# A change to a kernel

A Trainium2 kernel in raw Bass. Each change is traced through the code before it is run; then its result is given, and at the end why.

## The inputs

From the reference program:

~~~python
D_MODEL = 1024
BATCH = 1
SEQ = 2048
DEPTH = 1
ATTN_HEADS = 8
KV_HEADS = 2
Q_PER_KV = ATTN_HEADS // KV_HEADS
HEAD_DIM = 64
D_ATTN = ATTN_HEADS * HEAD_DIM
D_KV = KV_HEADS * HEAD_DIM
WINDOW = 128
BLOCK = 128
NUM_BUCKETS = 32
MAX_DISTANCE = 128
D_SSM = 512
SSM_GROUP = 16
N_SSM_GROUPS = D_SSM // SSM_GROUP
SSM_STATE = 64
N_DIRS = 2
N_BRANCHES = 2
EPS = 1e-6
NEG_INF = -1e30
D_IN = D_ATTN + 2 * D_KV + D_ATTN + 2 * D_SSM + N_BRANCHES * D_MODEL
SPLITS = (D_ATTN,
          D_ATTN + D_KV,
          D_ATTN + 2 * D_KV,
          2 * D_ATTN + 2 * D_KV,
          2 * D_ATTN + 2 * D_KV + D_SSM,
          2 * D_ATTN + 2 * D_KV + 2 * D_SSM)
D_MIX = D_MODEL
ATTN_HEADS_2 = 4
QK_NOPE_DIM = 128
QK_ROPE_DIM = 64
QK_HEAD_DIM = QK_NOPE_DIM + QK_ROPE_DIM
V_HEAD_DIM = 128
ATTN_WIDTH = ATTN_HEADS_2 * V_HEAD_DIM
Q_LORA_RANK = 256
KV_LORA_RANK = 128
ROPE_THETA = 10000.0
Q_BLOCK = 128
LRU_WIDTH = D_MIX - ATTN_WIDTH
LRU_HEADS = 4
CONV_WIDTH = 4
LRU_C = 8.0
def setup_inputs(seed=0):
    out = dict(first_inputs(seed))
    for name, value in second_inputs(seed + 1).items():
        if name != "x":
            out[name + "_2"] = value
    return out
def setup_inputs(seed=0):
    import zlib
    import numpy as np
    out = dict(_drawn_inputs(seed))
    spreads = {}
    factors = {'norm_gain': 5.748,
     'b_gate': 8.0,
     'attn_sink': 8.0,
     'ssm_a_re': 64.0,
     'ssm_a_im': 2.793,
     'ssm_log_dt': 2.903,
     'ssm_b_re': 3.746,
     'ssm_b_im': 3.616,
     'ssm_c_re': 3.399,
     'ssm_c_im': 3.391,
     'b_glu': 8.0,
     'norm1_g_2': 3.147,
     'q_a_norm_2': 7.001,
     'kv_a_norm_2': 4.613,
     'q_norm_2': 8.0,
     'k_norm_2': 8.0,
     'lru_ba_2': 28.549,
     'lru_bx_2': 20.953,
     'attn_out_norm_2': 11.848,
     'lru_out_norm_2': 11.089,
     'b_router_group_2': 17.292,
     'b_router_expert_2': 20.927,
     'conv_b_2': 2.756,
     'norm2_g_2': 4.729}
    for name, (base, spread) in spreads.items():
        noise = np.random.default_rng([zlib.crc32(name.encode()), seed]).standard_normal(out[name].shape)
        drawn = base * np.exp(spread * noise) if base else spread * noise
        out[name] = __import__('jax').numpy.asarray(drawn.astype(out[name].dtype))
    for name, factor in factors.items():
        out[name] = (out[name] * factor).astype(out[name].dtype)
    return out
~~~

## The kernel

This version passes the check below. Parts that the changes do not touch are left out, as marked.

~~~python
from contextlib import ExitStack
import numpy as np
import concourse.bass as bass
from concourse import mybir
F32 = mybir.dt.float32
I32 = mybir.dt.int32
U32 = mybir.dt.uint32
ALU = mybir.AluOpType
ACT = mybir.ActivationFunctionType
AX = mybir.AxisListType
ADD, SUB, MUL, MAX, MIN = ALU.add, ALU.subtract, ALU.mult, ALU.max, ALU.min
BYP = ALU.bypass
S, D, EPS = 2048, 1024, 1e-6
NT = S // 128
G = 32
NBLK = 63
# ... lines 17 to 23 stand in the diff
        self.nc, self.ctx = nc, ctx
        self.sems, self.count, self.value, self.emits = {}, {}, {}, False
    def sem(self, name):
        if name not in self.sems:
            self.sems[name] = self.ctx.enter_context(self.nc.semaphore("s_" + name))
        return self.sems[name]
    def inc(self, name, *event, by=1):
        self.count[name] = self.count.get(name, 0) + by
        if event:
            self.value[(name,) + event] = self.count[name]
        return self.sem(name), by
    def dma(self, name, *event):
        return self.inc(name, *event, by=16)
    def at(self, name, *event):
        if any(isinstance(x, int) and x < 0 for x in event):
            return self.sem(name), 0
        return self.sem(name), self.value[(name,) + event] if self.emits else 0
# ... lines 41 to 55 left out
        self.do, self.seen = engine, {}
    def wait_ge(self, sem, value):
        if value > self.seen.get(sem.name, 0):
            self.seen[sem.name] = value
            self.do.wait_ge(sem, value)
def build(nc, T, out):
    ctx = ExitStack()
    with ctx:
        K = Counts(nc, ctx)
        inc, dma, at, last = K.inc, K.dma, K.at, K.last
        arena = ctx.enter_context(nc.sbuf_tensor("arena", [128, 207 * 256], F32))
        pst = ctx.enter_context(nc.psum_tensor("pst", [128, 8, 512], F32))
        def reg(kb, *shape):
            o = int(round(kb * 256))
            n = 1
            for x in shape:
                n *= x
            assert o + n <= 207 * 256, (kb, shape)
            v = arena[:, o:o + n]
            if len(shape) == 2:
                v = v.rearrange("p (a b) -> p a b", a=shape[0])
            if len(shape) == 3:
                v = v.rearrange("p (a b c) -> p a b c", a=shape[0], b=shape[1])
            return v
# ... lines 80 to 82 left out
        zad = dram("zad", [NT, 128, 512])
        zsd = dram("zsd", [4, 128, S])
        sgd = dram("sgd", [16, 128, S])
# ... lines 86 to 88 left out
        pwd = dram("pwd", [G, 128, 864])
        rotd = dram("rotd", [G, 128, 1024])
        od = dram("od", [NT, 128, 512])
        rtf = dram("rtf", [8192, 2])
        def bank(i, n=512):
            return pst[:, i, 0:n]
# ... lines 95 to 103 left out
        def trs(t, pairs):
            for o, i in pairs:
                x = t.do.transpose(o, i, ident[0:i.shape[0], 0:i.shape[0]])
            return x
        def acopy(a, o, i, scale=None, bias=None):
            if scale is None and bias is None:
                return a.do.activation(o, i, ACT.Copy)
            return a.do.activation(o, i, ACT.Identity, bias=0.0 if bias is None else bias,
                                   scale=1.0 if scale is None else scale)
# ... lines 113 to 149 left out
        WS = [reg(128, 4096), reg(144, 4096)]
# ... lines 151 to 170 left out
        def ac_norm(a):
            for j in range(4):
# ... lines 173 to 176 left out
                for k in range(0, 8, 2):
                    a.wait_ge(*at("ld_fg", "fgains"))
                    a.wait_ge(*at("norm_pe", "hT", j, k))
                    acopy(a, hT[:, k, j * 512:(j + 1) * 512], bank(k % 4),
# ... lines 181 to 184 left out
                rsqrt(v, "norm_ve", rin[:, 4 * j:4 * j + 4], ss[:, 4 * j:4 * j + 4], 1.0 / D, 4, "rin", j)
                v.wait_ge(*at("norm_ve", "rin", j))
                for i in range(4 * j, 4 * j + 4):
                    v.do.tensor_scalar(X[:, i, :], X[:, i, :], rin[:, i:i + 1], None,
                                       MUL).then_inc(*inc("norm_ve", "xn", i))
                for k in range(1, 8, 2):
                    v.wait_ge(*at("ld_fg", "fgains"))
                    v.wait_ge(*at("norm_pe", "hT", j, k))
                    vcopy(v, hT[:, k, j * 512:(j + 1) * 512], bank(k % 4),
                          scale=fgains[:, k:k + 1]).then_inc(*inc("norm_ve", "hT", j, k))
        def te_norm(t):
            t.wait_ge(*at("const_po", "ident"))
            for j in range(4):
                t.wait_ge(*at("norm_ve", "xn", 4 * j + 3))
                for k in range(8):
                    b = k % 4
# ... lines 201 to 208 stand in the diff
            w3 = WS[0].rearrange("p (k n) -> p k n", k=8)
            t.wait_ge(*at("ld_w0", "w_u"))
            t.wait_ge(*hT_evac(3, 6))
            t.wait_ge(*hT_evac(3, 7))
            t.wait_ge(*at("norm_ac", "sq", 15))
            for n in range(16):
                hf, s = n // 8, n % 8
                b = 4 + n % 4
                t.wait_ge(*at("u_ac", "Ust", n - 4))
                mm(t, bank(b), [(hT[:, k, hf * 1024 + s:hf * 1024 + 1024:8], w3[:, k, :])
                                for k in range(8)]).then_inc(*inc("u_pe", "Ust", n))
            t.wait_ge(*at("u_ac", "Ust", 15))
            for g in range(0, G, 2):
                b = (g // 2) % 4
                t.wait_ge(*(at("u_ac", "Ug", g - 8) if g >= 8 else hT_evac(3, 4 + b)))
                trs(t, [(bank(b)[:, (2 * u + hf) * 128:(2 * u + hf + 1) * 128], Ust[:, hf, g + u, :])
                        for u in range(2) for hf in range(2)]).then_inc(*inc("u_pe", "Ug", g))
        def ac_u(a):
            for n in range(16):
                hf, s = n // 8, n % 8
# ... lines 229 to 234 stand in the diff
                      bank((g // 2) % 4)).then_inc(*inc("u_ac", "Ug", g))
        bgc = cols[:, 64:80]
        al = reg(160, 2, 64, 9)
        r8 = reg(168.5, 64)
        sgn = reg(168.75, 4)
        dcol = reg(168.875, 32)
        coef = reg(169, 2, 64)
        Uj = reg(169.5, 2, 8, 64)
        prm = reg(173.5, 24, 64)
        P_ = lambda i: prm[:, i, :]
        def sp_prm(s):
            s.do.dma_start(bgc, T["b_gatec"]).then_inc(*dma("ld_bgc", "bgc"))
            s.do.dma_start(prm[:, 0:3, :], T["ssm_p"].rearrange("p (a b) -> p a b", a=3)
                           ).then_inc(*dma("ld_prm", "prm"))
            s.do.dma_start(sgn, T["sgn"]).then_inc(*dma("ld_sgn", "sgn"))
            s.do.dma_start(dcol, T["dcol"]).then_inc(*dma("ld_sgn", "dcol"))
# ... lines 251 to 266 left out
        def ac_prm(a):
            a.wait_ge(*at("prm_ve", "angle"))
            a.do.activation(P_(11), P_(7), ACT.Sin, scale=0.5).then_inc(*inc("prm_ac", "sin2"))
            a.do.activation(P_(12), P_(7), ACT.Sin, scale=0.25).then_inc(*inc("prm_ac", "sin4"))
# ... lines 271 to 333 left out
            own(v, q).tensor_copy(su, sn).then_inc(*inc(q))
            for j in range(11):
                tt(v, q, s1, cu, cu, MUL)
                tt(v, q, s2, su, su, MUL)
                tt(v, q, s3, s1, s2, ADD)
                ts(v, q, s3, s3, -0.5, 1.5, MUL, ADD)
                co, so = (cu, su) if j < 3 else (Uj[:, 0, j - 3, :], Uj[:, 1, j - 3, :])
                tt(v, q, co, cu, s3, MUL)
                tt(v, q, so, su, s3, MUL, *(["turns"] if j == 10 else []))
                if j < 10:
                    tt(v, q, s3, co, so, MUL)
                    tt(v, q, s1, so, so, MUL)
                    ts(v, q, cu, s1, -2.0, 1.0, MUL, ADD)
                    ts(v, q, su, s3, 2.0, None, MUL, BYP)
        PARTS = ["g0", "g1", "g2", "g3", "zs", "za"]
        WSRC = {"za": T["w_za"], "zs": T["w_zg"][0], "g0": T["w_zg"][1], "g1": T["w_zg"][2], "g2": T["w_zg"][3],
# ... lines 350 to 356 stand in the diff
            return at("ld_wac" if k >= 2 else f"ld_w{PSLOT[k]}", "pj", k)
        def pj_free(n):
# ... lines 359 to 366 stand in the diff
            b = 5 + n % 3
            w3 = WS[PSLOT[k]].rearrange("p (k n) -> p k n", k=8)
            t.wait_ge(*pj_weights(k))
            t.wait_ge(*(pj_free(n - 3) if n >= 3 else at("u_ac", "Ust", 13 + n)))
            if PARTS[k] == "za":
                pairs = [(hT[:, c, j * 128:(j + 1) * 128], w3[:, c, :]) for c in range(8)]
            else:
                pairs = [(w3[:, c, m * 128:(m + 1) * 128], hT[:, c, u * 512:(u + 1) * 512]) for c in range(8)]
            mm(t, bank(b), pairs).then_inc(*inc("proj_pe", "tile", n))
        def ac_proj(a, n):
            k, j = n // 16, n % 16
            m, u = j // 4, j % 4
            b, o = 5 + n % 3, pj_stage(n)
            if n < 4:
                a.wait_ge(*at("u_pe", "Ug", 30))
            elif n < PRE2:
                a.wait_ge(*pj_stored(n - 4))
            else:
                if n >= PRE2 + 2:
                    a.wait_ge(*pj_stored(n - 2))
                ready_prep(a)
            a.wait_ge(*at("proj_pe", "tile", n))
            if PARTS[k][0] == "z":
                a.do.activation(o, bank(b), ACT.Tanh, scale=0.5).then_inc(*inc("proj_ac", "tile", n))
                dst = zad[j] if PARTS[k] == "za" else zsd[m][:, u * 512:(u + 1) * 512]
                ready = at("pjz_ve", "tile", n)
            else:
                gi = k * 4 + m
                a.wait_ge(*at("prm_ve", "bgc"))
                a.do.activation(o, bank(b), ACT.Tanh, scale=0.5, bias=bgc[:, gi:gi + 1]
                                ).then_inc(*inc("proj_ac", "tile", n))
                a.wait_ge(*at("proj_ac", "tile", n))
                a.do.activation(o, o, ACT.Copy, scale=0.5, bias=0.5).then_inc(*inc("proj_ac", "half", n))
                dst = sgd[gi][:, u * 512:(u + 1) * 512]
                ready = at("proj_ac", "half", n)
            if n < PRE2:
                a.wait_ge(*ready)
                a.do.dma_start(dst, o).then_inc(*dma(f"st_pg{n % 4}", "pj", n))
            if j == 1 and 1 <= k < 5:
                a.wait_ge(*at("proj_pe", "tile", 16 * k - 1))
                a.do.dma_start(WS[PSLOT[k + 1]], WSRC[PARTS[k + 1]]).then_inc(*dma("ld_wac", "pj", k + 1))
        def ve_proj(v, n):
            if n < 64:
                return
            b, o = 5 + n % 3, pj_stage(n)
            v.wait_ge(*at("proj_ac", "tile", n))
            v.do.tensor_scalar(o, o, 0.5, 0.5, MUL, ADD).then_inc(*inc("pjz_ve"))
            tt(v, "pjz_ve", o, o, bank(b), MUL, "tile", n)
        def sp_proj(s, n):
            if n < PRE2:
                return
            k, j = n // 16, n % 16
            m, u = j // 4, j % 4
            dst = zad[j] if PARTS[k] == "za" else zsd[m][:, u * 512:(u + 1) * 512]
            s.wait_ge(*at("pjz_ve", "tile", n))
            s.do.dma_start(dst, pj_stage(n)).then_inc(*dma(f"st_sg{n % 2}", "pj", n))
        BC = reg(173.5, 4, 8, 16)
        BAs = reg(175.5, 4, 256)
        CAs = reg(179.5, 4, 288)
        QAs = reg(184, 4, 288)
        tp_ = reg(188.5, 4, 144)
        Bb = small[:, 64:448].rearrange("p (r a b) -> p r a b", r=3, a=8)
        Ec, Es = reg(196, 4, 256), reg(200, 4, 256)
        etmp = reg(205, 4, 128)
        def pw_stored(e, q4):
            for k in range(4):
                e.wait_ge(*at(f"st_pw{k}", "pw", q4))
        def rot_stored(e, q2):
            for r in range(2):
# ... lines 436 to 444 stand in the diff
                pw_stored(s, q4 - 1)
                s.do.dma_start(BC.rearrange("p a b c -> p (a b c)"), T["bc"][q4]).then_inc(*dma("ld_bc", "bc", q4))
                dst = pwd[4 * q4:4 * q4 + 4]
                s.wait_ge(*at("mat_ve", "QA", q4))
                s.do.dma_start(dst[:, :, 0:256].rearrange("g p n -> p g n"), BAs).then_inc(*dma("st_pw0", "pw", q4))
                s.do.dma_start(dst[:, :, 256:544].rearrange("g p n -> p g n"), CAs).then_inc(*dma("st_pw1", "pw", q4))
                s.do.dma_start(dst[:, :, 544:832].rearrange("g p n -> p g n"), QAs).then_inc(*dma("st_pw2", "pw", q4))
                s.do.dma_start(dst[:, :, 832:864].rearrange("g p n -> p g n"),
                               Bb[:, 0, :, :].rearrange("p (g d) c -> p g (d c)", g=4)
                               ).then_inc(*dma("st_pw3", "pw", q4))
        def ve_mat(v):
            q = "mat_ve"
            v.wait_ge(*at("prm_ve", "turns"))
            for q4 in range(8):
                c8_ = slice(8 * q4, 8 * q4 + 8)
                B1, B2, C1, C2 = (BC[:, k, :, :] for k in range(4))
# ... lines 461 to 501 left out
        def po_rot(p):
            q = "rot_po"
            p.wait_ge(*at("prm_ve", "turns"))
            for q2 in range(16):
                cl = slice(4 * q2, 4 * q2 + 4)
                rot_stored(p, q2 - 1)
                own(p, q).memset(Ec[:, :, 0:1], 1.0).then_inc(*inc(q))
                own(p, q).memset(Es[:, :, 0:1], 0.0).then_inc(*inc(q))
                for j in range(8):
                    n = 1 << j
                    uc = bc(Uj[:, 0, j, cl], 2, [128, 4, n])
                    us = bc(Uj[:, 1, j, cl], 2, [128, 4, n])
                    c_, s_ = Ec[:, :, 0:n], Es[:, :, 0:n]
                    co, so = Ec[:, :, n:2 * n], Es[:, :, n:2 * n]
                    x_ = etmp[:, :, 0:n]
                    tt(p, q, x_, s_, us, MUL)
                    tt(p, q, co, c_, uc, MUL)
                    tt(p, q, co, co, x_, SUB)
                    tt(p, q, x_, s_, uc, MUL)
                    tt(p, q, so, c_, us, MUL)
                    tt(p, q, so, so, x_, ADD, *(["rot", q2] if j == 7 else []))
                dst = rotd[2 * q2:2 * q2 + 2].rearrange("g p (r n) -> r p g n", r=2)
                p.wait_ge(*at(q, "rot", q2))
                for r in range(2):
# ... lines 526 to 538 stand in the diff
                    p[:, 544:832].rearrange("p (d n) -> p d n", d=2))
        def sp_s5_load(s, g):
            i = g % 2
            if g < 2:
                ready_prep(s)
            s.wait_ge(*at("s5_pe", "y", g - 2))
            pw_stored(s, g // 4)
            s.do.dma_start(PWb[i], pwd[g]).then_inc(*dma(f"ld_lp{i}"))
            s.wait_ge(*at("s5_ve", "pad", i))
            s.do.dma_start(Bpad[i][:, :, 112:128], pwd[g][:, 832:864].rearrange("p (d c) -> p d c", d=2)
                           ).then_inc(*dma(f"ld_lp{i}", "b", g))
            s.wait_ge(*at("s5_ve", "G", g - 2))
            rot_stored(s, g // 2)
            s.do.dma_start(RTb[i].rearrange("p a b c -> p (a b c)"), rotd[g]).then_inc(*dma(f"ld_lr{i}", "rot", g))
        def te_s5_first(t, g):
            i = g % 2
            BA, CA, _ = pw_views(g)
            t.wait_ge(*at(f"ld_lp{i}", "b", g))
            t.wait_ge(*(at("s5_ve", "M", g - 1) if g else at("u_ac", "Ug", 24)))
# ... lines 558 to 563 left out
            x.then_inc(*inc("s5_pe", "M", g))
            t.wait_ge(*(at("s5_ac", "bp", g - 1) if g else at("u_ac", "Ug", 26)))
            trs(t, [(bank(1)[:, d * 128:(d + 1) * 128], BA[:, d, :]) for d in range(2)]
                ).then_inc(*inc("s5_pe", "BA", g))
# ... lines 568 to 572 left out
        def ve_s5_first(v, g):
            v.wait_ge(*at("s5_pe", "M", g))
            v.wait_ge(*at("s5_pe", "y", g - 2))
            v.wait_ge(*at("ld_sgn", "dcol"))
            v.do.scalar_tensor_tensor(out=Ms[g % 2], in0=ident, scalar=dcol[:, g:g + 1], in1=bank(0)[:, 0:128],
                                      op0=MUL, op1=ADD).then_inc(*inc("s5_ve", "M", g))
        def ac_s5_first(a, g):
            pv = bank(1)[:, 0:256].rearrange("p (d x) -> p d x", d=2)
            o = BPT[g % 2]
            if g == 0:
                ready_prep(a)
            a.wait_ge(*at("s5_pe", "BA", g))
            a.wait_ge(*at("s5_pe", "v", g - 2, 1))
            a.do.activation(o[:, :, 0:128], pv, ACT.Copy).then_inc(*inc("s5_ac"))
            a.do.activation(o[:, :, 128:192], pv[:, :, 64:128], ACT.Copy).then_inc(*inc("s5_ac"))
            a.do.activation(o[:, :, 192:256], pv[:, :, 0:64], ACT.Copy, scale=-1.0).then_inc(*inc("s5_ac", "bp", g))
        def te_s5_states(t, g):
            i = g % 2
            t.wait_ge(*at("s5_ac", "bp", g))
            for d in range(2):
                u_ = Ug[:, g, :] if d == 0 else Ug[:, g, ::-1]
                t.wait_ge(*(at("s5_ve", "v2", g - 1, d) if g else at("u_ac", "Ug", 28 + 2 * d)))
                t.do.matmul(bank(2 + d)[:, 0:256], BPT[i][:, d, 0:128], u_, start=True, stop=True)
                t.do.matmul(bank(2 + d)[:, 256:512], BPT[i][:, d, 128:256], u_, start=True, stop=True
                            ).then_inc(*inc("s5_pe", "v", g, d))
        def ve_s5_states(v, g):
            i = g % 2
            e = RTb[i]
            v.wait_ge(*at(f"ld_lr{i}", "rot", g))
            for d in range(2):
                v.wait_ge(*at("s5_pe", "v", g, d))
# ... lines 604 to 614 left out
            v.wait_ge(*at("s5_pe", "y", g - 1))
            v.wait_ge(*at("s5_ve", "G0"))
            for d in range(2):
                v.wait_ge(*at("s5_ve", "w", g, d))
                for r in range(2):
                    o = Gs[:, r, 0, 1:257] if d == 0 else Gs[:, r, 1, 255::-1]
                    v.do.tensor_tensor(o, Wst[d], e[:, r, d, :], MUL
                                       ).then_inc(*inc("s5_ve", *(["G", g] if d and r else [])))
        def te_s5_out(t, g):
            i = g % 2
            _, CA, QA = pw_views(g)
            t.wait_ge(*at("s5_ve", "M", g))
            t.wait_ge(*at("s5_ve", "G", g))
            t.wait_ge(*(at("s5_ac", "Y", g - 1) if g else at("u_ac", "Ust", 12)))
            for h in range(2):
                o = bank(4)[:, h * 128:(h + 1) * 128]
                t.do.matmul(o, Ug[:, g, h * 128:(h + 1) * 128], Ms[i], start=True, stop=False)
                for d, lo in ((0, 16), (1, 0)):
                    for r, A_ in enumerate((CA, QA)):
                        x = t.do.matmul(o, Gs[:, r, d, h * 128 + d:h * 128 + d + 128], A_[:, d, lo:lo + 128],
# ... lines 635 to 649 stand in the diff
                acc += (16 * len(PARTS) - PRE2) / (4 * G + 1)
                now = []
                while acc >= 1:
                    if n < 16 * len(PARTS):
                        now.append(n)
                        n += 1
                    acc -= 1
                made.append(now)
            made[-1] += range(n, 16 * len(PARTS))
            return made
        LATE = late_tiles()
        def te_s5(t):
            te_s5_first(t, 0)
            for n in LATE[0]:
                te_proj(t, n)
            for g in range(G):
# ... lines 666 to 668 left out
                if g + 1 < G:
# ... lines 670 to 675 left out
        def ve_s5(v):
            ve_s5_pad(v)
            ve_s5_first(v, 0)
            for n in LATE[0]:
                ve_proj(v, n)
            for g in range(G):
                ve_s5_states(v, g)
                for n in LATE[4 * g + 1]:
                    ve_proj(v, n)
                if g + 1 < G:
                    ve_s5_first(v, g + 1)
                for n in LATE[4 * g + 2] + LATE[4 * g + 3] + LATE[4 * g + 4]:
                    ve_proj(v, n)
        def ac_s5(a):
# ... lines 690 to 692 left out
            for g in range(G):
                for n in LATE[4 * g + 1]:
                    ac_proj(a, n)
                if g + 1 < G:
# ... lines 697 to 702 left out
        def sp_s5(s):
# ... lines 704 to 707 left out
            for g in range(G):
                for n in LATE[4 * g + 1] + LATE[4 * g + 2] + LATE[4 * g + 3]:
                    sp_proj(s, n)
                if g + 2 < G:
# ... lines 712 to 714 left out
        stg = [reg(164.5, 512), reg(166.5, 512)]
        yT = reg(96, 4, S)
        ssmT = reg(64, 4, S)
        bgl = cols[:, 80:88]
        def yT_evac(n):
            return at("glu_ve" if n % 2 else "glu_ac", "yT", n)
        def yT_all(e):
            e.wait_ge(*yT_evac(14))
            e.wait_ge(*yT_evac(15))
        def sp_glu(s):
            s.do.dma_start(bgl[:, 0:4], T["b_gluc"]).then_inc(*dma("ld_bgc", "bgl"))
            s.wait_ge(*at("proj_pe", "tile", 79))
            s.do.dma_start(WS[1][:, 0:2048], T["w_glu"]).then_inc(*dma("ld_w1", "w_glu"))
            for n in range(16):
                m, us = n // 4, slice(n % 4 * 512, n % 4 * 512 + 512)
                s.wait_ge(*pj_stored(64 + n))
# ... lines 731 to 744 stand in the diff
            a.wait_ge(*at("glu_ve", "bgl"))
            yT_all(a)
            for n in range(16):
                m, u = n // 4, n % 4
                a.wait_ge(*at("glu_pe", "glu", n))
# ... lines 750 to 764 stand in the diff
            yT_all(t)
            for n in range(16):
                m, u = n // 4, n % 4
                if n >= 4:
                    t.wait_ge(*at("glu_ac", "tanh", n - 4))
                elif u == 0:
                    t.wait_ge(*at("s5_ac", "Y", G - 1))
                else:
                    t.wait_ge(*pj_free(92 + u))
                mm(t, bank(4 + u), [(w3[:, k, m * 128:(m + 1) * 128], yT[:, k, u * 512:(u + 1) * 512])
# ... lines 775 to 782 stand in the diff
            v.wait_ge(*at("ld_bgc", "bgl"))
            ts(v, "glu_ve", bgl[:, 0:4], bgl[:, 0:4], 0.5, None, MUL, BYP, "bgl")
            for n in range(16):
                m, us = n // 4, slice(n % 4 * 512, n % 4 * 512 + 512)
                o = ssmT[:, m, us]
                v.wait_ge(*at("glu_ac", "tanh", n))
                v.do.tensor_scalar(o, o, 0.5, 0.5, MUL, ADD).then_inc(*inc("glu_ve"))
                yT_all(v)
                tt(v, "glu_ve", o, o, yT[:, m, us], MUL)
                v.wait_ge(*at(f"ld_z{n % 2}", "zs", n))
                tt(v, "glu_ve", o, o, stg[n % 2], MUL, "ssm", n)
        def glu_done(e):
            e.wait_ge(*at("glu_pe", "glu", 15))
            e.wait_ge(*at("glu_ve", "ssm", 15))
        qT = reg(96, 4, S)
        kT = reg(160, S)
# ... lines 799 to 804 left out
        def sp_qkv(s):
            s.wait_ge(*at("proj_pe", "tile", 95))
            s.do.dma_start(WS[0], T["w_q"]).then_inc(*dma("ld_w0", "w_q"))
            s.wait_ge(*at("glu_pe", "glu", 15))
            s.do.dma_start(WS[1][:, 0:2048], T["w_kv"]).then_inc(*dma("ld_w1", "w_kv"))
        def te_qkv(t):
            w3 = WS[0].rearrange("p (k n) -> p k n", k=8)
            t.wait_ge(*at("ld_w0", "w_q"))
            for n in range(16):
                m, u = n // 4, n % 4
                t.wait_ge(*(qkv_evac(n - 4) if n >= 4 else at("glu_ac", "tanh", 12 + u)))
                mm(t, bank(4 + u), [(w3[:, k, m * 128:(m + 1) * 128], hT[:, k, u * 512:(u + 1) * 512])
                                    for k in range(8)]).then_inc(*inc("qkv_pe", "tile", n))
            w3 = WS[1][:, 0:2048].rearrange("p (k n) -> p k n", k=8)
            t.wait_ge(*at("ld_w1", "w_kv"))
# ... lines 820 to 837 left out
        def ac_qkv(a):
            glu_done(a)
            for n in range(0, 24, 2):
                o, i, scale = qkv_out(n)
                a.wait_ge(*at("qkv_pe", "tile", n))
                acopy(a, o, i, scale=scale).then_inc(*inc("qkv_ac", "tile", n))
# ... lines 844 to 856 left out
        def sp_bias(s):
# ... lines 858 to 865 left out
            src = bass.AP(tensor=bd.tensor, offset=0, ap=[[1, 128], [512, 8], [1, 384]])
            s.do.dma_start(biasR, src).then_inc(*dma("ld_bias", "bias"))
# ... lines 868 to 881 left out
        def ac_bias(a):
            a.wait_ge(*at("bias_pe", "brow"))
            a.do.activation(brow, bank(3)[0:8, :], ACT.Copy, scale=-1.0).then_inc(*inc("bias_ac", "brow"))
            a.wait_ge(*at("qkv_pe", "tile", 23))
            for h in range(8):
                a.wait_ge(*at("bias_pe", "bias", h))
                acopy(a, bias[:, h, :], bank(h % 3)[:, 0:384]).then_inc(*inc("bias_ac", "bias", h))
# ... lines 889 to 900 left out
        def sp_mod_start(s):
            bias_and_qkv(s)
            for c in range(2):
                s.do.dma_start(MW[c], T["w_ada"][c]).then_inc(*dma(f"ld_w{c}", "mw", c))
# ... lines 905 to 931 left out
        def ve_mod(v, n):
# ... lines 933 to 939 left out
            if k == 0:
                v.wait_ge(*at(f"ld_w{c % 2}", "mw", c))
# ... lines 942 to 946 left out
        def sp_mod(s, n):
            c, k = n // 8, n % 8
            if k == 0 and 0 < c and c + 1 < 12:
                s.wait_ge(*at("mod_ve", "acc", c - 1))
                s.do.dma_start(MW[(c + 1) % 2], T["w_ada"][c + 1]).then_inc(*dma(f"ld_w{(c + 1) % 2}", "mw", c + 1))
# ... lines 952 to 1007 left out
        def sp_win(s, i):
            n = i // 8
            if i % 8 == 0:
                s.wait_ge(*pj_stored(80 + n))
                s.wait_ge(*at("win_ve", "O", n - 2))
                s.wait_ge(*at("bias_ac", "bias", 7))
                s.do.dma_start(Zb[n % 2], zad[n]).then_inc(*dma(f"ld_z{n % 2}", "za", n))
        def te_win_turn(t, i):
# ... lines 1016 to 1019 left out
            trs(t, [(bank(b)[:, u * 128:(u + 1) * 128], Pb[i % 3][:, u * 128:(u + 1) * 128]) for u in range(k1 - k0)]
                ).then_inc(*inc("win_pe", "PT", i))
        def any_win_turn(e, i):
# ... lines 1023 to 1029 left out
            else:
                acopy(e, o, x).then_inc(*inc("win_ac", "PT", i))
# ... lines 1032 to 1041 left out
        def ve_win_scale(v, n):
# ... lines 1043 to 1056 left out
            v.wait_ge(*at(f"ld_z{n % 2}", "za", n))
# ... lines 1058 to 1062 left out
        def te_win_finish(t, n):
            t.wait_ge(*at("win_ve", "O", n))
            t.wait_ge(*(at("mod_ve", "strip", n) if n < 12 else bank7_turned(n - 1)))
            trs(t, [(bank(7)[:, u * 128:(u + 1) * 128], Ob[n % 2][:, u * 128:(u + 1) * 128]) for u in range(4)]
                ).then_inc(*inc("win_pe", "OT", n))
        def any_win_finish(e, n):
# ... lines 1069 to 1072 left out
            else:
                acopy(e, o, x).then_inc(*inc("win_ac", "OT", n))
# ... lines 1075 to 1124 left out
        def gate_stored(e, d):
            for n in range(4 * d, 4 * d + 4):
                e.wait_ge(*pj_stored(n))
        def sp_br(s):
            win_done(s)
            for d in range(8):
                i = d % 2
                s.wait_ge(*at("br_pe", "ssm", d - 2, 3))
                s.do.dma_start(BW[i].rearrange("p a b -> p (a b)"), T["w_br"][d]).then_inc(*dma(f"ld_w{i}", "w_br", d))
                s.wait_ge(*at("br_ve", "sum", d - 2, 3))
                gate_stored(s, d)
                s.do.dma_start(sga[i], sgd[d]).then_inc(*dma(f"ld_sga{i}", "sg", d))
                gate_stored(s, 8 + d)
                s.do.dma_start(sgs[i], sgd[8 + d]).then_inc(*dma(f"ld_sgs{i}", "sg", d))
# ... lines 1139 to 1144 left out
        def te_br(t):
            win_done(t)
            for d in range(8):
                t.wait_ge(*at(f"ld_w{d % 2}", "w_br", d))
# ... lines 1149 to 1183 left out
        def sp_out(s):
            br_done(s)
            s.do.dma_start(fgb, T["fgb"]).then_inc(*dma("ld_fgb", "fgb"))
            for c in range(2):
                s.do.dma_start(WO[c].rearrange("p a b -> p (a b)"), T["w_out"][c]).then_inc(*dma(f"ld_w{c}", "w_out"))
# ... lines 1189 to 1194 left out
        def te_out(t):
            br_done(t)
            for i in range(NT + 2):
                if i < NT:
                    for c in range(2):
                        b = (2 * i + c) % 4
                        t.wait_ge(*at(f"ld_w{c}", "w_out"))
# ... lines 1202 to 1204 left out
                if i >= 2:
                    j = i - 2
                    t.wait_ge(*at("out_ve", "hn", j))
                    for hb in range(2):
                        b = 4 + 2 * (j % 2) + hb
                        t.wait_ge(*h1_evac(j - 2, hb))
                        trs(t, [(bank(b)[:, u * 128:(u + 1) * 128], hn[j % 2][:, (4 * hb + u) * 128:(4 * hb + u + 1) * 128])
# ... lines 1212 to 1244 left out
        def ac_out(a):
            q = "out_ac"
            br_done(a)
            for i in range(NT + 2):
# ... lines 1249 to 1251 left out
                if i >= 2:
# ... lines 1253 to 1255 left out
                    for u in range(4):
                        k = 4 + u
                        acopy(a, h1T(k)[:, j * 128:(j + 1) * 128], bank(5 + 2 * (j % 2))[:, u * 128:(u + 1) * 128],
# ... lines 1259 to 1276 left out
        def sp_lru(s):
# ... lines 1278 to 1282 left out
            for dst in (h2d, out):
                s.do.dma_start(dst[S:S + 128, :].rearrange("p (r n) -> p r n", r=4),
                               zero.unsqueeze(1).to_broadcast([128, 4, 256])).then_inc(*dma("st_pad", "pad"))
            for hd in range(2):
                s.do.dma_start(WS[hd][:, 0:2048], T["w_lx"][hd]).then_inc(*dma(f"ld_w{hd}", "w_lx", hd))
            for hd in range(4):
                s.wait_ge(*at("lru_ve", "out", hd))
                s.do.dma_start(lrd[hd], gls[hd % 2]).then_inc(*dma(f"st_lr{hd % 2}", "lr", hd))
                if hd + 2 < 4:
                    s.wait_ge(*at("lru_pe", "gl", hd, 3))
                    s.do.dma_start(WS[hd % 2][:, 0:2048], T["w_lx"][hd + 2]
                                   ).then_inc(*dma(f"ld_w{hd % 2}", "w_lx", hd + 2))
# ... lines 1295 to 1297 left out
        def te_lru_project(t, hd, u):
            w3 = WS[hd % 2][:, 0:2048].rearrange("p (k n) -> p k n", k=8)
            us = slice(u * 512, (u + 1) * 512)
            b = 2 * (u % 2)
            t.wait_ge(*at(f"ld_w{hd % 2}", "w_lx", hd))
# ... lines 1303 to 1309 left out
        def ac_lru_project(a, hd, u):
# ... lines 1311 to 1315 left out
            acopy(a, xls[hd % 2][:, 3 + u * 512:515 + u * 512], bank(b)).then_inc(*inc("lru_ac", "xl", hd, u))
# ... lines 1317 to 1319 left out
            a.do.activation(gls[hd % 2][:, us], bank(b + 1), ACT.Gelu_apprx_tanh).then_inc(*inc("lru_ac", "gl", hd, u))
# ... lines 1321 to 1487 left out
        def sp_lat(s):
            lru_done(s)
            s.do.dma_start(WS[0][:, 0:3584], T["w_lat"]).then_inc(*dma("ld_w0", "w_lat"))
        def te_lat(t):
            w3 = WS[0][:, 0:3584].rearrange("p (k n) -> p k n", k=8)
            t.wait_ge(*at("ld_w0", "w_lat"))
# ... lines 1494 to 1500 left out
            for n in range(12):
# ... lines 1502 to 1504 left out
                trs(t, [(bank(m)[:, u * 128:(u + 1) * 128], LAT[:, 4 * j + u, m * 128:(m + 1) * 128])
# ... lines 1506 to 1532 left out
        def ac_lat(a):
# ... lines 1534 to 1538 left out
            for n in range(0, 12, 2):
                o, x, scale = lat_out(n)
                a.wait_ge(*at("lat_pe", "T", n))
                acopy(a, o, x, scale=scale).then_inc(*inc(q, "T", n))
# ... lines 1543 to 1553 left out
        def ve_rope(v):
# ... lines 1555 to 1561 left out
            for dst, shift, name in ((sn_, 0.0, "sin"), (cs_, 1.5707963267948966, "cos")):
# ... lines 1563 to 1565 left out
                stt(v, q, dst, an2, -6.28125, an_, MUL, ADD)
                stt(v, q, dst, an2, -0.0019340515136718750, dst, MUL, ADD)
                stt(v, q, dst, an2, -(TWO_PI - 6.28125 - 0.0019340515136718750), dst, MUL, ADD)
                ts(v, q, dst, dst, shift, None, ADD, BYP)
                ts(v, q, dst, dst, -3.1415925, 3.1415925, MAX, MIN, name)
        def ac_rope(a):
            for dst, name in ((sn_, "sin"), (cs_, "cos")):
                a.wait_ge(*at("rope_ve", name))
                a.do.activation(dst, dst, ACT.Sin).then_inc(*inc("rope_ac", name))
# ... lines 1575 to 1632 left out
        def ac_qk_evac(a, i):
            u = i % 2
            a.wait_ge(*at("qk_pe", "kv", i, 1))
            acopy(a, V2[:, i, :], bank(3)).then_inc(*inc("qk_ac", "v", i))
            a.wait_ge(*at("qk_ve", "k", i))
            for h in range(8):
                n = 192 if h < 4 else 128
                col = 8 * (h // 4) + 4 * u + h % 4
                src = (qt if h < 4 else kt)[:, 4 * u + h % 4, :]
                a.wait_ge(*at("qk_ac", "s", 8 * i + h - 2))
                a.do.activation(junk[h % 2][:, 0:n], src, ACT.Square, accum_out=s10[:, col:col + 1]
# ... lines 1644 to 1682 left out
        def te_qk_pair(t, i):
            for u in range(2):
                t.wait_ge(*at("qk_ve", "kt", i))
                t.wait_ge(*at("qk_ve", "rT", i + u - 2))
                trs(t, [(bank(4 + u)[:, h * 128:(h + 1) * 128], qt[:, 4 * u + h, 0:128]) for h in range(4)]
                    ).then_inc(*inc("qk_pe", "qn", i + u))
                t.wait_ge(*at("qk_ac", "kn", i + u - 2))
                trs(t, [(bank(6 + u)[:, h * 128:(h + 1) * 128], kt[:, 4 * u + h, :]) for h in range(4)]
                    ).then_inc(*inc("qk_pe", "kn", i + u))
            for u in range(2):
                t.wait_ge(*at("qk_ve", "rq", i + 1))
                t.wait_ge(*at("qk_ac", "qn", i + u))
                trs(t, [(bank(4 + u)[:, c * 128:(c + 1) * 128], rq[:, u, c * 128:(c + 1) * 128]) for c in range(4)]
                    ).then_inc(*inc("qk_pe", "r", i + u))
        def ac_qk_pair(a, i):
            lru_done(a)
            a.wait_ge(*at("prm_ve", "qk_gain"))
            for u in range(2):
                tk_ = slice((i + u) * 128, (i + u + 1) * 128)
                a.wait_ge(*at("qk_pe", "qn", i + u))
                acopy(a, qn[:, :, tk_], bank(4 + u).rearrange("p (a b) -> p a b", a=4), scale=fgains[:, 19:20]
                      ).then_inc(*inc("qk_ac", "qn", i + u))
                a.wait_ge(*at("qk_pe", "kn", i + u))
                acopy(a, kn[:, :, tk_], bank(6 + u).rearrange("p (a b) -> p a b", a=4), scale=fgains[:, 20:21]
# ... lines 1707 to 1758 left out
        def te_mla_score(t, r):
# ... lines 1760 to 1762 left out
            half = slice((h % 2) * 64, (h % 2) * 64 + 64)
# ... lines 1764 to 1766 left out
            for c0 in range(0, nk, 512):
# ... lines 1768 to 1770 left out
                x = t.do.matmul(o, qr[half, h // 2, tk_], kr_[half, h // 2, c0:c1], start=False, stop=True)
# ... lines 1772 to 1792 left out
        def te_mla_turn(t, n):
# ... lines 1794 to 1797 left out
            trs(t, [(bank(b)[:, (j - j0) * 128:(j - j0 + 1) * 128], PB[r % 3][:, j * 128:(j + 1) * 128])
                    for j in range(j0, min(j0 + 4, ROWS[r][0] + 1))]).then_inc(*inc("mla_pe", "PT", n))
        def any_mla_turn(e, n):
# ... lines 1801 to 1806 left out
            else:
                acopy(e, PT2[n % 4][:, 0:k], bank(4 + n % 2)[:, 0:k]).then_inc(*inc("mla_ac", "PT", n))
# ... lines 1809 to 1898 left out
        def sp_mix(s):
            mla_done(s)
            for c in range(2):
                s.do.dma_start(WO2[c].rearrange("p a b -> p (a b)"), T["w_out2"][c]
                               ).then_inc(*dma(f"ld_w{c}", "w_out2"))
# ... lines 1904 to 1910 left out
        def te_mix(t):
            mla_done(t)
            for j in range(4):
                t.wait_ge(*at("mix_ve", "ot", 4 * j + 3))
                for m in range(4):
                    n = 4 * j + m
                    t.wait_ge(*mA_evac(n - 4))
                    trs(t, [(bank(m)[:, u * 128:(u + 1) * 128], ot[(j % 2) * 4 + u][:, m * 128:(m + 1) * 128])
# ... lines 1919 to 1944 left out
        def ac_mix(a):
            mla_done(a)
            for n in range(0, 16, 2):
                j = n // 4
                a.wait_ge(*at("mix_pe", "mA", n))
                acopy(a, mA[:, n % 4, j * 512:(j + 1) * 512], bank(n % 4), scale=fgains[:, 21 + n % 4:22 + n % 4]
# ... lines 1951 to 1971 left out
        def te_o2(t):
            mix_done(t)
            for i in range(NT + 2):
                if i < NT:
                    tk_ = slice(i * 128, (i + 1) * 128)
                    for c in range(2):
                        t.wait_ge(*at(f"ld_w{c}", "w_out2"))
# ... lines 1979 to 1981 left out
                if 1 <= i <= NT:
                    j = i - 1
                    t.wait_ge(*at("o2_ve", "xn", j))
                    for hb in range(2):
                        t.wait_ge(*at("o2_ac", "xnT", j - 1, hb))
                        trs(t, [(bank(4 + hb)[:, u * 128:(u + 1) * 128],
# ... lines 1988 to 2023 left out
        def ac_o2(a):
# ... lines 2025 to 2027 left out
            for i in range(NT + 1):
# ... lines 2029 to 2031 left out
                if i >= 1:
                    j = i - 1
                    a.wait_ge(*at("o2_pe", "lg", j - 2))
                    for hb in range(2):
                        a.wait_ge(*at("o2_pe", "xnT", j, hb))
                        for u in range(4):
                            k = 4 * hb + u
                            acopy(a, xnT[j % 2][:, k, :], bank(4 + hb)[:, u * 128:(u + 1) * 128],
# ... lines 2040 to 2101 left out
        def te_rt(t):
# ... lines 2103 to 2109 left out
            trs(t, [(bank(7)[0:1, 0:128], bcol[:, 1:2])]).then_inc(*inc("rt_pe", "bE"))
            t.wait_ge(*at("ld_idf", "idf"))
            t.wait_ge(*at("rt_ve", "bE"))
            trs(t, [(bank(7)[:, 64 * o:64 * o + 64], idf[0:64, :, o]) for o in range(2)]
# ... lines 2114 to 2208 left out
        def te_moe_turn(t, b):
            t.wait_ge(*at(f"moe_xr{b % 3}", "xr", b))
            for hb in range(2):
                t.wait_ge(*at("moe_ac", "xT", b - 1, hb))
                trs(t, [(bank(hb)[:, u * 128:(u + 1) * 128], xr[b % 3][:, (4 * hb + u) * 128:(4 * hb + u + 1) * 128])
                        for u in range(4)]).then_inc(*inc("moe_pe", "turn", b, hb))
        def ac_moe_turn(a, b):
            a.wait_ge(*at("moe_pe", "up", b - 2))
            for hb in range(2):
                a.wait_ge(*at("moe_pe", "turn", b, hb))
                for u in range(4):
                    k = 4 * hb + u
                    acopy(a, xT[b % 2][:, k, :], bank(hb)[:, u * 128:(u + 1) * 128], scale=modc[:, 24 + k:25 + k],
# ... lines 2222 to 2242 left out
        def te_moe_down(t, b):
            t.wait_ge(*at("moe_ve", "hid", b))
            t.wait_ge(*at("moe_ve", "hT", b - 1))
            trs(t, [(bank(4)[:, u * 128:(u + 1) * 128], hh[b % 2][:, u * 128:(u + 1) * 128]) for u in range(2)]
# ... lines 2247 to 2321 left out
        def tensor(t):
            te_norm(t)
            te_u(t)
            for n in range(PRE2):
                te_proj(t, n)
            te_s5(t)
            te_glu(t)
            te_qkv(t)
            te_bias(t)
            te_win(t)
            te_br(t)
            te_out(t)
            te_lru(t)
            te_lat(t)
            te_qk(t)
            te_mla(t)
            te_mix(t)
            te_o2(t)
            te_rt(t)
            guarded(t, te_moe_run)
        def vector(v):
# ... lines 2343 to 2350 stand in the diff
            ve_bias(v)
            ve_win(v)
            ve_br(v)
            ve_out(v)
            ve_lru(v)
            ve_lat(v)
            ve_rope(v)
            ve_qk(v)
            ve_mla(v)
            ve_mix(v)
            ve_o2(v)
            ve_rt(v)
            guarded(v, ve_moe_run)
# ... lines 2364 to 2370 stand in the diff
            ac_glu(a)
            ac_qkv(a)
            ac_bias(a)
            ac_win(a)
            ac_out(a)
            ac_lru(a)
            ac_lat(a)
            ac_rope(a)
            ac_qk(a)
            ac_mla(a)
            ac_mix(a)
            ac_o2(a)
            ac_rt(a)
            guarded(a, ac_moe_run)
        def gpsimd(p):
            po_const(p)
# ... lines 2387 to 2434 left out
def lay(x, norm_gain, w_in, b_gate, attn_sink, rel_bias_table, ssm_a_re, ssm_a_im, ssm_log_dt, ssm_b_re, ssm_b_im,
# ... lines 2436 to 2441 left out
        K, N = w.shape
# ... lines 2443 to 2473 left out
    ldt = np.broadcast_to(ssm_log_dt[0][:, :, None], (2, G, 64))[None]
# ... lines 2475 to 2477 left out
    o["dcol"] = np.tile(ssm_d[0].reshape(G, 16).T, (8, 1))
# ... lines 2479 to 2523 left out
def kernel(**inputs):
# ... lines 2525 to 2528 left out
    T = {k[3:]: nc.dram_tensor(k, v.shape, mybir.dt.from_np(v.dtype), kind="ExternalInput").ap()
# ... lines 2530 to 2534 left out
~~~

## The check

Each version is built for the chip and then run in the instruction-level simulator with its race detector on. The run must end, and the outputs must be finite and agree with the reference within bounds. A version can fail by a data race, a semaphore race, a deadlock, NaN or inf, wrong values, a read of memory that it has not written, or a refusal by the build. The simulator fills memory that was never written with NaN and refuses most reads of bytes that still belong to an earlier tile.

## Change 1, to the kernel above

~~~diff
--- before.py
+++ after.py
@@ -17,7 +17,7 @@
 TWO_PI = 6.283185307179586
 MAGIC = 12582912.0
 BIG = 1e30
-PRE, PRE2 = 64, 76
+PRE, PRE2 = 64, 32
 TAILS = [48, 51, 54]
 class Counts:
     def __init__(self, nc, ctx):
@@ -201,8 +201,8 @@
                     t.wait_ge(*(hT_evac(j, k - 4) if k >= 4 else hT_evac(j - 1, k + 4)))
                     trs(t, [(bank(b)[:, u * 128:(u + 1) * 128], X[:, 4 * j + u, k * 128:(k + 1) * 128])
                             for u in range(4)]).then_inc(*inc("norm_pe", "hT", j, k))
-        Ust = reg(64, 2, 32, 128)
-        Ug = reg(96, G, 256)
+        Ug = reg(64, G, 256)
+        Ust = reg(96, 2, 32, 128)
         def sp_u(s):
             s.do.dma_start(WS[0], T["w_u"]).then_inc(*dma("ld_w0", "w_u"))
         def te_u(t):
@@ -229,6 +229,9 @@
                 a.wait_ge(*at("u_pe", "Ust", n))
                 acopy(a, Ust[:, hf, :, s * 16:s * 16 + 16],
                       bank(4 + n % 4).rearrange("p (g c) -> p g c", g=32)).then_inc(*inc("u_ac", "Ust", n))
+                if n == 3:
+                    ac_prm(a)
+            a.do.dma_start(WS[0], WSRC["g1"]).then_inc(*dma("ld_w0", "pj", 1))
             for g in range(0, G, 2):
                 a.wait_ge(*at("u_pe", "Ug", g))
                 acopy(a, Ug[:, g:g + 2, :].rearrange("p a b -> p (a b)"),
@@ -350,7 +353,7 @@
                 "g3": T["w_zg"][4]}
         PSLOT = [1, 0, 1, 0, 1, 0]
         def pj_stage(n):
-            return reg(64 + 2 * (n % 4), 512) if n < PRE2 else reg(164.5 + 2 * (n % 2), 512)
+            return reg(96 + 2 * (n % 4), 512) if n < PRE2 else reg(164.5 + 2 * (n % 2), 512)
         def pj_stored(n):
             return at(f"st_pg{n % 4}" if n < PRE2 else f"st_sg{n % 2}", "pj", n)
         def pj_weights(k):
@@ -359,8 +362,6 @@
             return at("proj_ac", "tile", n) if n < 64 else at("pjz_ve", "tile", n)
         def sp_proj_first(s):
             s.do.dma_start(WS[1], WSRC["g0"]).then_inc(*dma("ld_w1", "pj", 0))
-            s.wait_ge(*at("u_pe", "Ust", 15))
-            s.do.dma_start(WS[0], WSRC["g1"]).then_inc(*dma("ld_w0", "pj", 1))
         def te_proj(t, n):
             k, j = n // 16, n % 16
             m, u = j // 4, j % 4
@@ -436,9 +437,8 @@
                 e.wait_ge(*at(f"st_rg{r}", "rot", q2))
         def ready_prep(e):
             e.wait_ge(*at("mat_ve", "QA", 7))
+            e.wait_ge(*at("u_pe", "Ug", 30))
             pw_stored(e, 7)
-            e.wait_ge(*at("rot_po", "rot", 15))
-            rot_stored(e, 15)
         def sp_mat(s):
             for q4 in range(8):
                 s.wait_ge(*at("prm_ve", "turns"))
@@ -526,13 +526,12 @@
                     p.do.dma_start(dst[r], (Ec, Es)[r].rearrange("p (g d) n -> p g (d n)", g=2)
                                    ).then_inc(*dma(f"st_rg{r}", "rot", q2))
         PWb = [reg(173.5 + 3.5 * i, 864) for i in range(2)]
-        RTb = [reg(196 + 4 * i, 2, 2, 256) for i in range(2)]
+        RTb = [reg(104 + 4 * i, 2, 2, 256) for i in range(2)]
         Bpad = [reg(160 + 2 * i, 2, 240) for i in range(2)]
-        BPT = [reg(169.5 + 2 * i, 2, 256) for i in range(2)]
+        BPT = [reg(113 + 2 * i, 2, 256) for i in range(2)]
         v1, v2, Wst = (([reg(o_ + i, 256) for i in range(2)]) for o_ in (181, 183, 185))
         Gs = reg(187, 2, 2, 260)
-        Ms = [reg(205 + 0.5 * i, 128) for i in range(2)]
-        Yst = reg(64, 2, 8, 512)
+        Ms = [reg(112 + 0.5 * i, 128) for i in range(2)]
         def pw_views(g):
             p = PWb[g % 2]
             return (p[:, 0:256].rearrange("p (d n) -> p d n", d=2), p[:, 256:544].rearrange("p (d n) -> p d n", d=2),
@@ -635,15 +634,12 @@
                                         start=False, stop=(d == 1 and r == 1))
             x.then_inc(*inc("s5_pe", "y", g))
         def ac_s5_out(a, g):
-            o = Yst[:, :, :, g * 16:g * 16 + 16]
-            src = bank(4)[:, 0:256].rearrange("p (h t c) -> p h t c", h=2, t=8)
             a.wait_ge(*at("s5_pe", "y", g))
-            if g == 0:
-                for n in range(PRE2 - 4, PRE2):
-                    a.wait_ge(*pj_stored(n))
-            for h in range(2):
-                a.do.activation(o[:, h, :, :], src[:, h, :, :], ACT.Copy
-                                ).then_inc(*inc("s5_ac", *(["Y", g] if h else [])))
+            acopy(a, Ug[:, g, :], bank(4)[:, 0:256]).then_inc(*inc("s5_ac", "Y", g))
+            if g % 4 == 3:
+                y = Ug[:, g - 3:g + 1, :].rearrange("p a b -> p (a b)")
+                a.wait_ge(*at("s5_ac", "Y", g))
+                a.do.activation(y, y, ACT.Gelu_apprx_tanh).then_inc(*inc("s5_ac", "gelu", g // 4))
         def late_tiles():
             made, acc, n = [], 0.0, PRE2
             for _ in range(4 * G + 1):
@@ -731,14 +727,10 @@
                 s.wait_ge(*(at("glu_ve", "ssm", n - 2) if n >= 2 else pj_stored(94 + n)))
                 s.do.dma_start(stg[n % 2], zsd[m][:, us]).then_inc(*dma(f"ld_z{n % 2}", "zs", n))
         def ac_glu(a):
-            a.wait_ge(*at("s5_ac", "Y", G - 1))
-            a.wait_ge(*at("s5_pe", "y", G - 1))
-            for h in range(2):
-                for s in range(0, 8, 2):
-                    a.do.activation(Yst[:, h, s:s + 2, :], Yst[:, h, s:s + 2, :], ACT.Gelu_apprx_tanh
-                                    ).then_inc(*inc("glu_ac", "gelu", h * 8 + s))
+            for n in range(PRE2 - 4, PRE2):
+                a.wait_ge(*pj_stored(n))
             for n in range(0, 16, 2):
-                h, m, s = n // 8, n // 2 % 4, n % 2 * 4
+                m, h, s = n // 4, n // 2 % 2, n % 2 * 4
                 a.wait_ge(*at("glu_pe", "yT", n))
                 dst = yT[:, m, h * 1024:(h + 1) * 1024].rearrange("p (n t) -> p t n", t=8)[:, s:s + 4, :]
                 acopy(a, dst, bank(n % 4).rearrange("p (t n) -> p t n", t=4)).then_inc(*inc("glu_ac", "yT", n))
@@ -750,15 +742,16 @@
                 a.do.activation(ssmT[:, m, u * 512:(u + 1) * 512], bank(4 + u), ACT.Tanh, scale=0.5,
                                 bias=bgl[:, m:m + 1]).then_inc(*inc("glu_ac", "tanh", n))
         def te_glu(t):
-            t.wait_ge(*at("glu_ac", "gelu", 14))
             for n in range(16):
-                h, m, s = n // 8, n // 2 % 4, n % 2 * 4
+                m, h, s = n // 4, n // 2 % 2, n % 2 * 4
+                t.wait_ge(*at("s5_ac", "gelu", 2 * m + 1))
                 if n < 4:
                     t.wait_ge(*(at("s5_ve", "M", G - 1), at("s5_ac", "bp", G - 1), at("s5_ve", "v2", G - 1, 0),
                                 at("s5_ve", "v2", G - 1, 1))[n])
                 else:
                     t.wait_ge(*yT_evac(n - 4))
-                trs(t, [(bank(n % 4)[:, u * 128:(u + 1) * 128], Yst[:, h, s + u, m * 128:(m + 1) * 128])
+                trs(t, [(bank(n % 4)[:, u * 128:(u + 1) * 128],
+                         Ug[:, 8 * m:8 * m + 8, h * 128 + (s + u) * 16:h * 128 + (s + u) * 16 + 16])
                         for u in range(4)]).then_inc(*inc("glu_pe", "yT", n))
             w3 = WS[1][:, 0:2048].rearrange("p (k n) -> p k n", k=4)
             t.wait_ge(*at("ld_w1", "w_glu"))
@@ -775,8 +768,10 @@
                                     for k in range(4)]).then_inc(*inc("glu_pe", "glu", n))
         def ve_glu(v):
             v.wait_ge(*at("s5_pe", "y", G - 1))
+            for n in range(PRE2 - 4, PRE2):
+                v.wait_ge(*pj_stored(n))
             for n in range(1, 16, 2):
-                h, m, s = n // 8, n // 2 % 4, n % 2 * 4
+                m, h, s = n // 4, n // 2 % 2, n % 2 * 4
                 v.wait_ge(*at("glu_pe", "yT", n))
                 dst = yT[:, m, h * 1024:(h + 1) * 1024].rearrange("p (n t) -> p t n", t=8)[:, s:s + 4, :]
                 vcopy(v, dst, bank(n % 4).rearrange("p (t n) -> p t n", t=4)).then_inc(*inc("glu_ve", "yT", n))
@@ -2343,8 +2338,6 @@
             ve_norm(v)
             ve_prm(v)
             ve_mat(v)
-            for n in range(PRE, PRE2):
-                ve_proj(v, n)
             ve_s5(v)
             ve_glu(v)
             ve_qkv(v)
@@ -2364,7 +2357,6 @@
         def scalar(a):
             ac_norm(a)
             ac_u(a)
-            ac_prm(a)
             for n in range(PRE2):
                 ac_proj(a, n)
             ac_s5(a)
~~~

### Trace

1. The diff, hunk by hunk.
- `PRE2` goes from 76 to 32.
- `Ug` moves to 64 KiB and `Ust` to 96 KiB.
- `ac_u` gains `ac_prm(a)` at n == 3 and the load of `WSRC["g1"]` into `WS[0]` on semaphore `ld_w0`.
- `pj_stage` for early tiles moves to 96..104.
- `sp_proj_first` loses the wait on `Ust` 15 and the g1 load.
- `ready_prep` loses the rot waits and gains `u_pe Ug 30`.
- `RTb` moves to 104, `BPT` to 113 and `Ms` to 112. `Yst` goes away.
- `ac_s5_out` writes `Ug[:, g, :]` and runs Gelu per four groups.
- `ac_glu`, `te_glu` and `ve_glu` are reindexed, `te_glu` to read `Ug`, with new store waits in `ac_glu` and `ve_glu`.
- `vector` loses `range(PRE, PRE2)` of `ve_proj`, and `scalar` loses its own `ac_prm`.

2. `PRE2 = 32` changes which tiles are late. `late_tiles` starts at n = 32 with `acc += (96 - 32) / 129`, which is 0.496 per slot. Slots 0 and 1 reach 0.496 and 0.992 and stay empty. Slot 2 reaches 1.488 and takes n = 32. Slot 3 reaches 0.984, and slot 4 takes n = 33. The tail goes to n = 95. Since `PARTS = ["g0", "g1", "g2", "g3", "zs", "za"]` and `k = n // 16`, tiles 32..63 (g2, g3) are now late. Previously the late tiles were 76..95, all of them zs or za.

3. Late gate tile n = 32 on the scalar engine has k = 2, m = 0, u = 0, gi = 8. `ac_proj` does Tanh into `o`, waits for it, then the Copy with `inc("proj_ac", "half", n)`. The store there is under `if n < PRE2`, so none is issued for 32. On the vector engine `ve_proj` does `if n < 64: return`, so `("pjz_ve", "tile", 32)` is not recorded. Who stores tile 32, and on which event?

4. `sp_s5` at g = 0 runs `LATE[1] + LATE[2] + LATE[3]`, which is [32], through `sp_proj(s, 32)`. The test `if n < PRE2: return` does not return. Then `dst = zad[j] if PARTS[k] == "za" else zsd[m][:, u * 512:(u + 1) * 512]` gives `zsd[0][:, 0:512]`, although the gate's home is `sgd[8]`. Next comes `s.wait_ge(*at("pjz_ve", "tile", n))`. The diff leaves `sp_proj` alone.

5. `at` returns `self.value[(name,) + event] if self.emits else 0`, and `self.value` is a plain `{}`. Entries come only from `inc` with that event. The only printed `inc` sites on `pjz_ve` are in `ve_proj`: one without an event, and the `tt(..., "pjz_ve", ..., "tile", n)` behind the n < 64 return. So a counting pass records keys for 64..95 only. In the emitting pass the lookup of `("pjz_ve", "tile", 32)` has no key and raises KeyError while the instruction stream is being written. The negative-index escape in `at` does not apply to 32. This follows at every schedule, because no schedule exists yet.

6. If the lookup were somehow harmless, the store would still carry gate data into `zsd`, `sgd[8..15]` would never be written, and `sp_br` reads `sgd[8 + d]`. That would be a second failure behind the first.

7. The g1 load on `ld_w0`: the preceding acopy for n = 15 waits `u_pe Ust 15`, so all reads of `WS[0]` by u matmuls are done before the load is issued. The semaphore is now raised from two queues: sync (w_u, then w_q) and scalar (pj 1). `inc` numbers events in the order the Python functions are traced. If sync is traced ahead of scalar, pj 1 gets a count above w_q's, and tensor would wait on later loads. The pass order lies in lines left out, so this remains open.

8. Memory moves. `Ug` takes 64..96 and `Ust` 96..128 (8192 floats each). Early staging 96..104 overlays `Ust`: `ac_proj` for n < 4 waits `u_pe Ug 30`, after which no transpose reads `Ust`. `RTb` 104..112, `Ms` 112..113 and `BPT` 113..117 are disjoint from the staging. `RTb` is written after `ready_prep`, which now holds Ug 30. `Ms` is written after `s5_pe M`, later on PE than Ug 30, and the Trainium skill's TensorE page says matmuls complete in program order. `BPT` is behind `ready_prep(a)`. These close.

9. Dropping the rot waits from `ready_prep`: the rot work uses `Uj` 169.5..173.5 and 196..207. The new S5 buffers use 104..117, 160..164, 173.5..180.5 and 181..191.1, and late staging uses 164.5..168.5. There is no overlap with rot memory, and `sp_s5_load` still waits `rot_stored(s, g // 2)` before reading `rotd`.

10. `ac_s5_out` overwrites `Ug[:, g, :]` after `s5_pe y g`, the last matmul that reads that group. Gelu on four groups waits `s5_ac Y g`, whose writes on the same queue precede it. `te_glu` waits `gelu 2 * m + 1`: for m = 0 that is event 1, covering groups 0..7; for m = 3 event 7, groups 24..31. The slice `Ug[:, 8m:8m+8, ...16]` gives 8 × 16 = 128 columns in group-channel order. This matches the old `Yst` order.

11. `yT` at 96..128 overlays staging and the S5 buffers. The evacuations wait the last four early stores on both engines, and `glu_pe yT` follows `s5_pe y 31`, which waited `s5_ve G 31`. That closes. `bgc` is still guarded by `prm_ve bgc`, so it does not depend on where `ac_prm` sits.

12. Weighing: the lookup in step 5 is certain and is met while the program is being built, before any simulated instruction. The wrong destination in step 6 and the open numbering in step 7 come later. The forecast is that the build stops on the wait of `sp_proj` for tile 32, on an event that nothing increments.

Verdict before the run: the build refuses it (chance of passing: 3 in 100).

### Result

The version was refused by the build.

~~~text
AssertionError: matmul: the stationary operand (lhsT) lowers to [[52992, 128], [256, 8], [1, 16]], which must be a [K, M] pattern with exactly one free dimension (got 3 dims including the partition dim); slice or rearrange lhsT so its free dims merge (the compiler back end: "RHS AP can only have one free dimension")
  line 2414, in _: tensor(Lane(e))
  line 2323, in tensor: te_glu(t)
  line 753, in te_glu: trs(t, [(bank(n % 4)[:, u * 128:(u + 1) * 128],
  line 106, in trs: x = t.do.transpose(o, i, ident[0:i.shape[0], 0:i.shape[0]])
~~~

## Trying a fix

The refused `lhsT` is the new `te_glu` slice of `Ug`: step 256 over 8 groups, step 1 over 16 channels. Since 8 x 16 needs a group step of 16, not 256, the two free dims cannot merge. Old `Yst` kept those 128 columns adjacent. A repair must regroup them without overwriting groups S5 still reads, so eight groups gather in an 8 KiB buffer, and Gelu writes the consumed `Ug` block in time-group-channel order. Two other faults of the change need mending. Steps 3 to 6 stand: `sp_proj` needs the gate event and `sgd`. Step 7 also bites: `w_u`, g1, `w_q` arrive in that order, but numbering the scalar function whole, before or after sync, cannot put `pj 1` between them. `ld_wac` is scalar's own count.

~~~diff
--- before.py
+++ after.py
@@ -232,5 +232,5 @@
                 if n == 3:
                     ac_prm(a)
-            a.do.dma_start(WS[0], WSRC["g1"]).then_inc(*dma("ld_w0", "pj", 1))
+            a.do.dma_start(WS[0], WSRC["g1"]).then_inc(*dma("ld_wac", "pj", 1))
             for g in range(0, G, 2):
                 a.wait_ge(*at("u_pe", "Ug", g))
@@ -358,5 +358,5 @@
             return at(f"st_pg{n % 4}" if n < PRE2 else f"st_sg{n % 2}", "pj", n)
         def pj_weights(k):
-            return at("ld_wac" if k >= 2 else f"ld_w{PSLOT[k]}", "pj", k)
+            return at("ld_wac" if k >= 1 else f"ld_w{PSLOT[k]}", "pj", k)
         def pj_free(n):
             return at("proj_ac", "tile", n) if n < 64 else at("pjz_ve", "tile", n)
@@ -419,6 +419,10 @@
             k, j = n // 16, n % 16
             m, u = j // 4, j % 4
-            dst = zad[j] if PARTS[k] == "za" else zsd[m][:, u * 512:(u + 1) * 512]
-            s.wait_ge(*at("pjz_ve", "tile", n))
+            if n < 64:
+                dst = sgd[k * 4 + m][:, u * 512:(u + 1) * 512]
+                s.wait_ge(*at("proj_ac", "half", n))
+            else:
+                dst = zad[j] if PARTS[k] == "za" else zsd[m][:, u * 512:(u + 1) * 512]
+                s.wait_ge(*at("pjz_ve", "tile", n))
             s.do.dma_start(dst, pj_stage(n)).then_inc(*dma(f"st_sg{n % 2}", "pj", n))
         BC = reg(173.5, 4, 8, 16)
@@ -533,4 +537,5 @@
         Gs = reg(187, 2, 2, 260)
         Ms = [reg(112 + 0.5 * i, 128) for i in range(2)]
+        Yg = reg(120, 16, 128)
         def pw_views(g):
             p = PWb[g % 2]
@@ -636,9 +641,12 @@
         def ac_s5_out(a, g):
             a.wait_ge(*at("s5_pe", "y", g))
-            acopy(a, Ug[:, g, :], bank(4)[:, 0:256]).then_inc(*inc("s5_ac", "Y", g))
-            if g % 4 == 3:
-                y = Ug[:, g - 3:g + 1, :].rearrange("p a b -> p (a b)")
+            a.wait_ge(*at("s5_ac", "gelu", g // 8 - 1))
+            acopy(a, Yg[:, :, g % 8 * 16:g % 8 * 16 + 16],
+                  bank(4)[:, 0:256].rearrange("p (a c) -> p a c", a=16)).then_inc(*inc("s5_ac", "Y", g))
+            if g % 8 == 7:
                 a.wait_ge(*at("s5_ac", "Y", g))
-                a.do.activation(y, y, ACT.Gelu_apprx_tanh).then_inc(*inc("s5_ac", "gelu", g // 4))
+                a.do.activation(Ug[:, g - 7:g + 1, :].rearrange("p a b -> p (a b)"),
+                                Yg.rearrange("p a b -> p (a b)"), ACT.Gelu_apprx_tanh
+                                ).then_inc(*inc("s5_ac", "gelu", g // 8))
         def late_tiles():
             made, acc, n = [], 0.0, PRE2
@@ -745,5 +753,5 @@
             for n in range(16):
                 m, h, s = n // 4, n // 2 % 2, n % 2 * 4
-                t.wait_ge(*at("s5_ac", "gelu", 2 * m + 1))
+                t.wait_ge(*at("s5_ac", "gelu", m))
                 if n < 4:
                     t.wait_ge(*(at("s5_ve", "M", G - 1), at("s5_ac", "bp", G - 1), at("s5_ve", "v2", G - 1, 0),
@@ -752,5 +760,5 @@
                     t.wait_ge(*yT_evac(n - 4))
                 trs(t, [(bank(n % 4)[:, u * 128:(u + 1) * 128],
-                         Ug[:, 8 * m:8 * m + 8, h * 128 + (s + u) * 16:h * 128 + (s + u) * 16 + 16])
+                         Ug[:, 8 * m + 4 * h + (s + u) // 2, (s + u) % 2 * 128:(s + u) % 2 * 128 + 128])
                         for u in range(4)]).then_inc(*inc("glu_pe", "yT", n))
             w3 = WS[1][:, 0:2048].rearrange("p (k n) -> p k n", k=4)
~~~

Each transpose now reads 128 adjacent columns, late gate stores have a recorded event and their own home, and `ld_wac` counts one queue. The gather buffer takes 120..128, clear of `BPT`; it coincides with `yT` for m = 3, whose evacuation follows Gelu 3 through the tensor engine. The next eight groups wait for the previous Gelu. The remaining risk is a race or deadlock from the relocated regions, or from denser late tiles in left-out code. Chance of passing: 73 in 100.

The patched version passed the check.

The run confirms that the transposes now lower and that the repaired version meets every check; the patched version was not run on a chip. It cures the fault, and gives up Gelu per four groups for one per eight. The `sp_proj` and `ld_wac` hunks were not tested alone. That `pj 1` cannot be numbered between `w_u` and `w_q` assumes each engine's function is traced whole, a guess at left-out lines.

## Why change 1 failed

A transpose takes its input as the stationary operand, and the build accepts there only a pattern with one free dimension, as its refusal states. The kernel before the change kept to that: it passed `Yst[:, h, s + u, m * 128:(m + 1) * 128]`, a single run at step 1. `Ug` keeps each group's columns apart, so the same elements in the same order no longer form one run.

On a chip. The build refuses this version, so no program exists and nothing reaches a chip.

The trace in hindsight. The forecast of a refusal was right, but for the wrong reason. Step 12, "the build stops on the wait of `sp_proj` for tile 32", is false: the build stopped in `te_glu`. Step 10 met the operand and checked its count and order, but did not ask whether it could be a stationary operand.

Steps 3 to 5 hold on the printed lines: tiles 32..63 record no `pjz_ve` event. The failing run did not reach that lookup, and the patched version mends it. Step 7's doubt about the numbering of `ld_w0` rests on left-out lines. The patched version removes the question by moving g1 to `ld_wac`; no run tested it alone.

To carry over. When a change makes a matmul or transpose read a different buffer, write out the new stationary operand's steps and counts and check that its free dimensions merge into one; the right element count and order are not enough.
